# A change to a kernel

A Trainium2 kernel in raw Bass. Each change is traced through the code before it is run; then its result is given, and at the end why.

## The inputs

From the reference program:

~~~python
D_MODEL = 1024
BATCH = 1
SEQ = 256
DEPTH = 1
D_MIX = D_MODEL
C_CONV = D_MIX // 4
C_POOL = D_MIX // 4
C_ATTN = D_MIX - C_CONV - C_POOL
DIFF_HEADS = 4
DIFF_HEAD_DIM = C_ATTN // (2 * DIFF_HEADS)
CONV_WIDTH = 31
POOL_WINDOWS = (2, 4, 8, 16)
POOL_GROUP = C_POOL // len(POOL_WINDOWS)
N_IN = 2 * C_CONV + C_POOL + 3 * C_ATTN
N_EXPERT_GROUPS = 4
EXPERTS_PER_GROUP = 4
N_EXPERTS = N_EXPERT_GROUPS * EXPERTS_PER_GROUP
D_EXPERT = D_MODEL // 4
MOE_TOP_K = 2
ATTN_BLOCK = 128
NORM_EPS = 1e-6
DEPTH_2 = 2
HEAD_DIM = 64
A_Q_HEADS = 8
A_KV_HEADS = 2
WINDOW = 128
B_HEADS = 8
WIN_ROWS = 8
WIN_COLS = 16
QCOLS = 16
KCOLS = QCOLS + WIN_COLS
C_Q_HEADS = 8
C_KV_HEADS = 2
A_Q = A_Q_HEADS * HEAD_DIM
A_KV = A_KV_HEADS * HEAD_DIM
B_W = B_HEADS * HEAD_DIM
C_Q = C_Q_HEADS * HEAD_DIM
C_KV = C_KV_HEADS * HEAD_DIM
BRANCH_WIDTH = A_Q
N_BRANCH = 3
IN_SIZES = (A_Q, A_KV, A_KV, B_W, B_W, B_W, C_Q, C_KV, C_KV, N_BRANCH * D_MODEL)
D_FF = 2816
META = 16
BLOCK = 128
def setup_inputs(seed=0):
    out = dict(first_inputs(seed))
    for name, value in second_inputs(seed + 1).items():
        if name != "x":
            out[name + "_2"] = value
    return out
def setup_inputs(seed=0):
    import zlib
    import numpy as np
    out = dict(_drawn_inputs(seed))
    spreads = {}
    factors = {'conv_b': 3.695,
     'conv_ln_g': 4.726,
     'conv_ln_b': 7.047,
     'conv_pw_b': 3.74,
     'pool_scale': 3.844,
     'q_norm_g': 4.844,
     'k_norm_g': 4.341,
     'router_g_b': 8.0,
     'router_e_b': 8.0,
     'ffn1_norm_2': 6.122,
     'mix_norm_2': 8.0,
     'sink_a_2': 8.0,
     'rpb_b_2': 6.469,
     'qnorm_c_2': 8.0,
     'knorm_c_2': 8.0,
     'ffn2_norm_2': 6.295,
     'final_norm_2': 2.726}
    for name, (base, spread) in spreads.items():
        noise = np.random.default_rng([zlib.crc32(name.encode()), seed]).standard_normal(out[name].shape)
        drawn = base * np.exp(spread * noise) if base else spread * noise
        out[name] = __import__('jax').numpy.asarray(drawn.astype(out[name].dtype))
    for name, factor in factors.items():
        out[name] = (out[name] * factor).astype(out[name].dtype)
    return out
~~~

## The kernel

This version passes the check below. Parts that the changes do not touch are left out, as marked.

~~~python
from contextlib import ExitStack
import numpy as np
import concourse.bass as bass
from concourse import mybir
F32 = mybir.dt.float32
F32R = mybir.dt.float32r
I32 = mybir.dt.int32
ALU = mybir.AluOpType
ACT = mybir.ActivationFunctionType
AX = mybir.AxisListType
P = 128
D = 1024
KD = D // P
SEQ = 256
META = 16
L = SEQ + META
EPS = 1e-6
LAYERS = 2
HD = 64
# ... lines 20 to 29 left out
HALVES, HALF = 3, BLK * P // 2
# ... lines 31 to 37 left out
QKV_T, GATE_T = 24, 24
# ... lines 39 to 104 left out
M_ID, M_ONES = 0, P
M_SEL16 = 2 * P
# ... lines 107 to 112 left out
NM = M_MA + 3 * L
# ... lines 114 to 122 left out
    def enter(self, i, per, first=0):
# ... lines 124 to 127 left out
        n0, term, per, first = self.stack.pop()
        assert self.n - (n0 - first * per) == per, (self.n - (n0 - first * per), per)
        self.term, self.n = term, n0 + per * turns
def build(nc, stream, xT, cols, mats, b1mats, rpbz, u_rows, out):
    with ExitStack() as ctx:
        def sb(name, shape, dt=F32):
            return ctx.enter_context(nc.sbuf_tensor(name, shape, dt))
        def sem(name):
            return ctx.enter_context(nc.semaphore(name))
# ... lines 137 to 145 left out
        G = sb("G", [P, GATE_T, L])
        v_tok = sb("v_tok", [P, 3, 6 * P])
        S_all = sb("S_all", [P, 8 * ST])
        PT = sb("PT", [P, 1024 + 512])
        att = sb("att", [P, 44])
        biasB = sb("biasB", [P, 2, 2, L])
        rstd = sb("rstd", [P, L])
        col = sb("col", [P, NC])
        mat = sb("mat", [P, NM])
        small = sb("small", [P, 256])
        p_meta = sb("p_meta", [P, 2, 2, MV])
        router_w = sb("router_w", [P, KD, 20])
        PS = ctx.enter_context(nc.psum_tensor("PS", [P, 8, 512], F32))
        ident, ones = mat[:, M_ID:M_ID + P], mat[:, M_ONES:M_ONES + P]
        Gf = G[:, :, :].rearrange("p a b -> p (a b)")
        vstage = [Gf[:, 5 * L + VS * i:5 * L + VS * (i + 1)] for i in range(2)]
        acc, sq, ms = G[:, 20, :], G[:, 21, :], G[:, 22, :]
        half_acc, half_sq = G[:, 18, :], G[:, 19, :]
        zero = small[:, 1:2]
# ... lines 165 to 168 left out
        Y = Gf[:, 5440:5952].rearrange("p (i t) -> p i t", i=2)
        YC = Gf[:, 5952:6464].rearrange("p (i t) -> p i t", i=2)
# ... lines 171 to 177 left out
        PTf = PT[:, 0:816]
        S_sb = S_all[:, 0:6 * L].rearrange("p (b n t) -> p b n t", b=2, n=3)
        S4 = S_all[:, 0:8 * ST].rearrange("p (u b q t) -> p u b q t", u=2, b=2, q=2)
        Sm = G[:, 21, :]
        PT_b = [PT[:, 0:512], PT[:, 512:1024]]
        PT2 = PT[:, 1024:1536]
# ... lines 184 to 190 left out
        S_f = S_all[:, :]
        v_f = v_tok[:, :, :].rearrange("p a b -> p (a b)")
        v1 = v_f[:, 0:1024].rearrange("p (k c) -> p k c", k=2)
        late = mat[:, M_TAB:M_TAB + 7 * L]
        U4 = [v_f[:, 1024:1024 + 4 * TAP_T].rearrange("p (g t) -> p g t", g=4),
              late[:, 0:4 * TAP_T].rearrange("p (g t) -> p g t", g=4)]
        YS = late[:, 1136:1648].rearrange("p (i t) -> p i t", i=2)
# ... lines 198 to 205 stand in the diff
        qk_gain = small[:, 188:190]
        squares = qk[:, 0:KD, 0:SEQ]
        def router_cols(at, n):
            return S_f[:, 1664 + at:1664 + at + n]
        def swap_tile(k):
            return G[:, 10 + k, :]
# ... lines 212 to 224 left out
        squares_summed, rstd_done = sem("squares_summed"), sem("rstd_done")
# ... lines 226 to 240 left out
        bias_landed = [sem(f"bias_landed{i}") for i in range(2)]
        gate_sig, mixed_ready, mix_hi_done, mix_lo_done = (
            sem("gate_sig"), sem("mixed_ready"), sem("mix_hi_done"), sem("mix_lo_done"))
        setup_done = sem("setup_done")
        half_summed, ones_landed = sem("half_summed"), sem("ones_landed")
# ... lines 246 to 251 stand in the diff
        u_stored = [sem(f"u_stored{i}") for i in range(2)]
        taps_landed = [sem(f"taps_landed{i}") for i in range(2)]
        conv_gate, conv_input, conv_done = (
            sem("conv_gate"), sem("conv_input"), sem("conv_done"))
        conv_squared, conv_root, conv_act = sem("conv_squared"), sem("conv_root"), sem("conv_act")
# ... lines 257 to 264 left out
        lam_products, lam_exp, exp1_done, logits1_ready = (
            sem("lam_products"), sem("lam_exp"), sem("exp1_done"), sem("logits1_ready"))
# ... lines 267 to 277 left out
        def misc_bank(e):
            return 2 + MISC_AT[e] % 2
        def misc_uses(e):
            return MISC_AT[e] // 2 + 1
# ... lines 282 to 298 left out
        def pair_hi(act, l, p):
            act.wait_ge(pv_out, l * PAIRS + p + 1)
            act.activation(a_hi[:, p, 0:SEQ], PS[:, 7, 0:SEQ], ACT.Copy).then_inc(o_hi_done, 1)
        def m_out(a, m):
            return a[:, 4 * m:4 * m + 4, SEQ:L], PS[:, 6, 0:64].rearrange("p (t i) -> p t i", t=4)
        def m_hi(act, l, m):
            act.wait_ge(m_pv_out, l * 3 + m + 1)
            to, of = m_out(a_hi, m)
            act.activation(to, of, ACT.Copy).then_inc(m_hi_done, 1)
        def sig(act, ob, l, k, nt):
            j = BRANCH_ORDER[k][1] * KD + BRANCH_ORDER[k][0]
            act.wait_ge(out_free, ob + (FFN_UP + KD + QKV_T + j + 1))
            act.activation(G[:, j, 0:nt], G[:, j, 0:nt], ACT.Sigmoid).then_inc(gate_sig, 1)
        def B1S(hd, m, qt, k):
            off = (hd % 2) * 6 * P + m * 3 * P + qt * P
            return S_f[:, off:off + k]
# ... lines 315 to 318 left out
        def b1c(hd, c, n=1):
# ... lines 320 to 325 left out
        def m_lo(dve, l, m):
            dve.wait_ge(m_hi_done, l * 3 + m + 1)
            to, of = m_out(a_lo, m)
            dve.tensor_tensor(to, of, m_out(a_hi, m)[0].bitcast(F32), ALU.subtract).then_inc(m_lo_done, 1)
        @block.sync
        def _(sp):
            def load_x(i):
                sp.dma_start(h[:, 2 * i:2 * i + 2, :], xT[:, 2 * i:2 * i + 2, :]).then_inc(h_landed[i], 16)
            def load_half(n, part):
                at = part * HALF
# ... lines 336 to 350 left out
            sp.dma_start(mat[:, 0:M_SEL16], mats[:, 0:M_SEL16]).then_inc(ones_landed, 16)
# ... lines 352 to 356 left out
            sp.dma_start(mat[:, M_SEL16:M_TAB], mats[:, M_SEL16:M_TAB]).then_inc(consts_landed, 16)
# ... lines 358 to 391 left out
        def _(act):
            def split_hi(n, slot):
# ... lines 394 to 400 left out
                act.activation(w_hi[:, slot, :], raw[:, slot, :], ACT.Copy).then_inc(hi_done, 1)
            def norm_hi(v, m, o, n_tok=L):
                act.wait_ge(out_free, o + 1)
                act.activation(x_hi[:, m, 0:n_tok], h[:, m, 0:n_tok], ACT.Copy,
                               scale=col[:, bass.ds(C_G + v * KD + m, 1)]).then_inc(x_hi_done, 1)
            ff = Count()
            def ffn_up(c0, slot0, o, tiles, n_tok, one_split=False):
                def finish(b, f, k):
                    act.wait_ge(a_ready, ff.now + k)
                    act.activation(a_hi[:, bass.ds(f, 1), 0:n_tok], S_sb[:, b, 2:3, 0:n_tok], ACT.Copy)\
# ... lines 411 to 437 left out
            def half_split_hi(n, part):
                act.wait_ge(raw_landed[n] if part else half_landed[n], 16)
                act.activation(w_hi[:, n, part * HALF:(part + 1) * HALF], raw[:, n, part * HALF:(part + 1) * HALF], ACT.Copy)\
                   .then_inc(hi_done if part else half_hi, 1)
            def x_split_hi(i):
                act.wait_ge(h_landed[i], 16)
                for m in (2 * i, 2 * i + 1):
                    act.activation(x_hi[:, m, :], h[:, m, :], ACT.Copy,
                                   scale=col[:, C_G + m:C_G + m + 1]).then_inc(x_hi_done, 1)
# ... lines 447 to 453 stand in the diff
            x_split_hi(1)
            half_split_hi(0, 1)
            x_split_hi(2)
            x_split_hi(3)
            square_in(KD // 2)
# ... lines 459 to 464 stand in the diff
                act.wait_ge(chunk_used, c + 1)
                act.activation(qk[:, t, 0:SEQ], PS[:, c % 2, 0:SEQ], ACT.Copy).then_inc(qk_raw, 1)
                act.activation(head_sq[:, t % 4, :], PS[:, c % 2, 0:SEQ], ACT.Square).then_inc(in_free[c % 2], 1)
            def values_out(j):
                e = f"v{j}"
                act.wait_ge(misc_out, MISC_AT[e] + 1)
                act.activation(v1[:, :, 2 * j * P:2 * (j + 1) * P], PS[:, misc_bank(e), 0:512].rearrange("p (k c) -> p k c", k=2),
                               ACT.Copy).then_inc(misc_free[misc_bank(e) % 2], 1)
# ... lines 473 to 479 left out
            def probs1_out(hd):
                act.wait_ge(turned1_done, hd + 1)
                act.activation(probs1(hd), PS[:, pair_bank(hd, 1), 0:3 * P], ACT.Copy).then_inc(probs1_copied, 1)
# ... lines 483 to 489 left out
            def head_mix_hi(hd):
                act.wait_ge(o_turned, hd + 1)
                act.activation(a_hi[:, 4 + hd, 0:SEQ], PS[:, pair_bank(hd, 1), 0:SEQ], ACT.Copy,
# ... lines 493 to 497 left out
            def conv_out():
                e = "conv"
                act.wait_ge(misc_out, MISC_AT[e] + 1)
                for i in range(2):
                    ins = act.activation(Y[:, i, :], PS[:, misc_bank(e), i * SEQ:(i + 1) * SEQ], ACT.Identity,
                                         bias=col[:, C_CONVB + i:C_CONVB + i + 1])
                    if i == 0:
                        ins.then_inc(conv_done, 1)
                    else:
                        ins.then_inc(misc_free[misc_bank(e) % 2], 1)
            def conv_square():
                act.wait_ge(misc_free[misc_bank("conv_mean") % 2], misc_uses("conv_mean"))
                for i in range(2):
                    act.activation(YS[:, i, :], YC[:, i, :], ACT.Square).then_inc(conv_squared, 1)
            def conv_silu():
                act.wait_ge(misc_free[misc_bank("conv_spread") % 2], misc_uses("conv_spread"))
# ... lines 514 to 516 left out
            def conv_mix_hi():
                act.wait_ge(misc_out, MISC_AT["pointwise"] + 1)
                for i in range(2):
                    act.activation(a_hi[:, i, 0:SEQ], PS[:, misc_bank("pointwise"), i * SEQ:(i + 1) * SEQ], ACT.Identity,
                                   bias=col[:, C_PWB + i:C_PWB + i + 1]).then_inc(conv_hi, 1)
            def pool_mix_hi():
                act.wait_ge(pool_out, 1)
                for i in range(2):
                    act.activation(a_hi[:, 2 + i, 0:SEQ], pool_acc(i), ACT.Copy,
# ... lines 526 to 529 left out
            for c in range(IN1 + OUT1):
                if 0 < c <= IN1 and IN1_ORDER[c - 1][0] in "qk":
                    head_tile(c - 1)
                if c == 1:
                    half_split_hi(2, 0)
                    half_split_hi(2, 1)
# ... lines 536 to 541 stand in the diff
                if c == 7:
                    values_out(0)
                    exp1(0)
                if c in (8, 18):
                    if c == 18:
# ... lines 547 to 557 left out
                if c == 11:
                    o_square(1)
                if c == 13:
                    conv_out()
                if c == 14:
# ... lines 563 to 568 stand in the diff
                    values_out(1)
                    exp1(2)
                if c == 20:
                    probs1_out(2)
                if c == 21:
# ... lines 574 to 596 left out
            act.activation(gate_sel, col[0:48, C_SEL:C_SEL + 16], ACT.Copy)
            act.activation(router_cols(420, 1), zero, ACT.Exp)
            act.wait_ge(rstd_spread, 1)
            act.activation(rstd[:, 0:SEQ], PS[:, 7, 0:SEQ], ACT.Copy).then_inc(rstd_done, 1)
# ... lines 601 to 608 left out
            act.activation(gates_T, PS[0:48, 5, 0:SEQ], ACT.Copy).then_inc(gates_hi, 1)
            split_hi(IN1 + OUT1 + 5, (IN1 + OUT1 + 5) % RING)
            def gates_out(half):
                for e in range(4 * half, 4 * half + 4):
                    k = B1E["gates_cast", e]
                    act.wait_ge(aux_out, k + 1)
                    act.activation(gates_bc[:, 2 * e:2 * e + 2, :], PS[:, 4 + k % 4, 0:512].rearrange("p (u t) -> p u t", u=2),
                                   ACT.Copy).then_inc(aux_free, 1)
# ... lines 617 to 624 left out
            def final_gain(m):
                act.wait_ge(out_free, OUTS - KD + m + 1)
                if m == KD - 2:
                    act.activation(small[:, 112:113], zero, ACT.Sqrt)
                if m == KD - 1:
                    act.activation(S_sb[:, 0, 0, 0:SEQ], h[:, m, 0:SEQ], ACT.Square).then_inc(h_squared, 1)
                act.activation(qk[:, m, 0:SEQ], h[:, m, 0:SEQ], ACT.Copy,
                               scale=col[:, C_G + 8 * KD + m:C_G + 8 * KD + m + 1]).then_inc(final_gained, 1)
            for l in range(LAYERS):
# ... lines 634 to 640 left out
                def swap(k):
                    act.wait_ge(out_free, ob + (o + QKV_AT[SWAP_SOURCE[k]] + 1))
                    for g in range(4):
                        act.activation(swap_tile(k)[32 * g:32 * g + 32, :], qk[32 * (g ^ 1):32 * (g ^ 1) + 32, ROPE_TILES[k], :],
                                       ACT.Copy).then_inc(swapped, 1)
                for t, (kind, i) in enumerate(QKV_ORDER):
                    split_hi(cb + (c + t + AHEAD), (sl + c + t + AHEAD) % RING)
                    if kind in ("kC", "qC"):
                        e = 0 if kind == "kC" else 1 + i
                        act.wait_ge(out_free, ob + (o + t + 1))
                        act.activation(G[:, e, :], qk[:, R_OF[kind] + i, :], ACT.Square).then_inc(c_squared, 1)
                    if t in SWAP_AT:
                        swap(SWAP_AT[t])
                    if t == SQRT_AT:
                        act.wait_ge(aux_free, l * LAYER_A + (B1_AUX + SUMC_IN_LAYER + 1))
                        act.activation(G[0:10, 9, :], G[0:10, 8, :], ACT.Sqrt).then_inc(c_sqrt, 1)
# ... lines 657 to 664 left out
                def turned0(p):
                    act.wait_ge(turned0_out, l * PAIRS + p + 1)
                    act.activation(PT_b[0], PS[:, 6, 0:512], ACT.Copy).then_inc(probsT_act, 1)
# ... lines 668 to 677 left out
                def m_turned(m):
                    act.wait_ge(m_turned_out, l * 3 + m + 1)
                    if m == 1:
                        act.activation(PTm[MV:MV + META, 0:192], PS[0:META, 6, 0:192], ACT.Copy).then_inc(m_probsT, 2)
                        return
                    act.activation(PTm, PS[:, 6, 0:256], ACT.Copy).then_inc(m_probsT, 1)
                    act.activation(PTm2[MV:MV + META, :], PS[0:META, 6, 256:384], ACT.Copy).then_inc(m_probsT, 1)
# ... lines 685 to 688 left out
                def meta_queries(m):
                    if m == 2:
                        act.wait_ge(roped, l * 10 + 10)
                    act.activation(q_meta[:, m // 2, :].rearrange("p (t i) -> p t i", t=4),
                                   qk[:, (R_QA, None, R_QC)[m]:(R_QA, None, R_QC)[m] + 4, SEQ:L], ACT.Copy).then_inc(q_meta_done, 1)
# ... lines 694 to 727 left out
                done = 4
                def mixed_hi(m):
                    act.wait_ge(mixed_ready, l * KD + m + 1)
                    act.activation(a_hi[:, 12 + m, 0:nt], S_sb[:, m % 2, 0, 0:nt], ACT.Copy).then_inc(mix_hi_done, 1)
# ... lines 732 to 751 left out
            act.activation(small[:, 108:110], small[:, 106:108], ACT.Sqrt).then_inc(ms_rooted, 1)
        @block.tensor
        def _(pe):
# ... lines 755 to 767 left out
            def pe_out1(n, b, m, kt, first, last):
                slot = n % RING
                hi, lo = w_hi[:, slot, b * P:(b + 1) * P], w_lo[:, slot, b * P:(b + 1) * P]
                to, xh, xl = out1_acc(m), a_hi[:, kt, 0:SEQ], a_lo[:, kt, 0:SEQ]
# ... lines 772 to 786 left out
            def stat(v):
                b = aux_begin()
                pe.wait_ge(squares_summed, v + 1)
                aux_end(pe.matmul(PS[:, b, 0:L], ones, acc, start=True, stop=True))
            def ffn_up(cb, slot0, ob, bk0, tiles, n_tok, v=None, beside=None, ready=None, within=None, second=None):
                def turn(c, o, first, behind=None):
                    for s in range(4):
# ... lines 794 to 796 left out
                        if first and s == 0 and v is not None:
                            stat(v)
# ... lines 799 to 825 left out
            def misc(e):
                if misc_uses(e) > 1:
                    pe.wait_ge(misc_free[misc_bank(e) % 2], misc_uses(e) - 1)
                return misc_bank(e)
# ... lines 830 to 841 left out
                    mm = product(PS[:, c % 2, 0:SEQ], c % RING, kt, x_hi[:, kt, 0:SEQ], x_lo[:, kt, 0:SEQ], kt == 0, kt == KD - 1)
                mm.then_inc(chunk_used, 1)
            def first_stat():
                pe.wait_ge(ones_landed, 16)
                b = misc("stat")
# ... lines 847 to 858 stand in the diff
                    for kind in "qk":
# ... lines 860 to 883 stand in the diff
                for i in range(2):
                    c = IN1_AT["v", 2 * j + i]
                    pe.wait_ge(in_free[c % 2], in_bank_uses(c))
                for kt in range(2):
                    for i in range(2):
                        mm = pe.transpose(PS[:, b, kt * SEQ + i * P:kt * SEQ + (i + 1) * P], v_stage[:, i, kt * P:(kt + 1) * P], ident)
                mm.then_inc(misc_out, 1)
            def scores1(hd):
# ... lines 892 to 894 left out
                for qt in range(2):
                    k = (qt + 1) * P
                    for m in range(2):
                        r = 64 * m
                        mm = pe.matmul(PS[:, pair_bank(hd, m), qt * P:qt * P + k], qk[r:r + 64, 2 * hd, qt * P:(qt + 1) * P],
                                       qk[r:r + 64, 2 * hd + 1, 0:k], start=True, stop=True, skip_group_check=True)
                mm.then_inc(scores1_out, 1)
            def turn1(hd):
                pe.wait_ge(probs1_mixed, 2 * (hd + 1))
                b = pair_bank(hd, 1)
                pe.transpose(PS[:, b, 0:P], B1S(hd, 0, 0, P), ident)
                pe.transpose(PS[:, b, P:2 * P], B1S(hd, 0, 1, P), ident)
                mm = pe.transpose(PS[:, b, 2 * P:3 * P], B1S(hd, 0, 1, SEQ)[:, P:2 * P], ident)
                mm.then_inc(turned1_done, 1)
            def pv1(hd):
                pe.wait_ge(probs1_copied, hd + 1)
                e = f"v{hd // 2}"
                pe.wait_ge(misc_free[misc_bank(e) % 2], misc_uses(e))
                b = pair_bank(hd, 0)
                for qt in range(2):
                    for kt in range(qt + 1):
                        o = P * (kt + 1) if qt else 0
                        mm = pe.matmul(PS[:, b, qt * P:(qt + 1) * P], probs1(hd)[:, o:o + P],
                                       v1[:, kt, hd * P:(hd + 1) * P], start=(kt == 0), stop=(kt == qt), skip_group_check=True)
                mm.then_inc(pv1_out, 1)
            def o_turn(hd):
                pe.wait_ge(o_scaled, hd // 2 + 1)
                for qt in range(2):
                    mm = pe.transpose(PS[:, pair_bank(hd, 1), qt * P:(qt + 1) * P], o_tok[hd % 2][:, qt * P:(qt + 1) * P], ident)
                mm.then_inc(o_turned, 1)
            def conv():
                b = misc("conv")
                pe.wait_ge(conv_w_landed, 16)
                for i in range(2):
                    pe.wait_ge(taps_landed[i], 4 * 16)
                    for j in range(TAPS):
                        for g in range(4):
                            mm = pe.matmul(PS[32 * g:32 * g + 32, b, i * SEQ:(i + 1) * SEQ], conv_w[:, i, g, j, :],
                                           U4[i][:, g, 4 * j:4 * j + SEQ], start=(j == 0), stop=(j == TAPS - 1), skip_group_check=True)
                mm.then_inc(misc_out, 1)
            def conv_mean():
                b = misc("conv_mean")
                pe.wait_ge(conv_done, 1)
                pe.matmul(PS[:, b, 0:SEQ], ones, Y[:, 0, :], start=True, stop=False)
                pe.wait_ge(misc_free[misc_bank("conv") % 2], misc_uses("conv"))
                pe.matmul(PS[:, b, 0:SEQ], ones, Y[:, 1, :], start=False, stop=True).then_inc(misc_out, 1)
            def conv_var():
# ... lines 942 to 947 left out
                mm.then_inc(misc_out, 1)
            def conv_spread():
# ... lines 950 to 954 left out
                mm.then_inc(misc_out, 1)
            def pointwise():
# ... lines 957 to 963 left out
                mm.then_inc(misc_out, 1)
# ... lines 965 to 1031 left out
            for x, kt in enumerate(KEYS_A):
# ... lines 1033 to 1035 left out
                for m in (2, 3, 6, 7, 0, 4, 1, 5):
                    if x == 0 and m < 2:
                        pe.wait_ge(misc_free[m], len(MISC) // 2)
# ... lines 1039 to 1078 left out
            def router_end():
# ... lines 1080 to 1083 left out
                for u in range(2):
                    pe.matmul(PS[:, b, 64 + 2 * u:66 + 2 * u], acc[:, u * P:(u + 1) * P], ones[:, 0:2], start=False, stop=False,
                              skip_group_check=True)
# ... lines 1087 to 1302 left out
            for u in range(2):
                pe.matmul(PS[:, b, 2 * u:2 * u + 2], acc[:, u * P:(u + 1) * P], ones[:, 0:2], start=(u == 0), stop=False,
                          skip_group_check=True)
# ... lines 1306 to 1311 left out
            for u in range(2):
                mm = pe.matmul(PS[:, b, 2 * u:2 * u + 2], S_sb[:, 0, 0, u * P:(u + 1) * P], ones[:, 0:2], start=False, stop=True,
                               skip_group_check=True)
# ... lines 1315 to 1323 left out
        def _(dve):
            st = Count()
            ax = Count()
            def step(ins):
                ins.then_inc(dve_step, st.up())
                dve.wait_ge(dve_step, st.now)
# ... lines 1330 to 1340 left out
            def inverse_root(x, y, done, k, t0=None, t1=None):
                n, r = x.shape[1], x.shape[0]
                if t0 is None:
                    t0, t1 = G[0:r, 21, 0:n], G[0:r, 23, 0:n]
                    dve.wait_ge(aux_free, ax.now)
                step(dve.tensor_scalar(t0.bitcast(I32), x.bitcast(I32), 1, None, ALU.logical_shift_right))
                step(dve.tensor_scalar(y.bitcast(I32), t0.bitcast(I32), -1.0, float(0x5F3759DF), ALU.mult, ALU.add))
                for i in range(3):
                    step(dve.tensor_tensor(t0, y, y, ALU.mult))
                    step(dve.scalar_tensor_tensor(t1, t0, -0.5, x, ALU.mult, ALU.mult))
                    ins = dve.scalar_tensor_tensor(y, t1, 1.5, y, ALU.add, ALU.mult)
                    if i < 2 or done is None:
                        step(ins)
                    else:
                        ins.then_inc(done, k)
            def mean_square(v):
                b = aux_bank()
                dve.tensor_scalar(ms, PS[:, b, 0:L], 1.0 / D, EPS, ALU.mult, ALU.add).then_inc(aux_free, ax.up())
                inverse_root(ms, rstd[:, :], rstd_done, 1)
                dve.wait_ge(rstd_done, v + 1)
            def residual(v, m, o, bk, coef, n_tok):
                dve.scalar_tensor_tensor(h[:, m, 0:n_tok], PS[:, bk, 0:n_tok], coef, h[:, m, 0:n_tok],
                                         ALU.mult, ALU.add).then_inc(out_free, 1)
# ... lines 1364 to 1367 left out
            def ffn_up(cb, slot0, ob, bk0, tiles, n_tok, v=None, experts=None, one_split=False, beside=None):
# ... lines 1369 to 1372 left out
                def turn(c, o, i, first):
                    f = i * 2
                    for s in range(4):
# ... lines 1376 to 1386 left out
                        if s % 2 == 0:
                            if first and s == 0 and experts == 0:
                                dve.wait_ge(rstd_done, 2)
                            dve.tensor_tensor(S_sb[:, b, 0, 0:n_tok], ps, rstd[:, 0:n_tok], ALU.mult).then_inc(out_free, 1)
# ... lines 1391 to 1421 left out
            dve.memset(S_f[:, 0:384], 1.0).then_inc(warm_ready, 1)
            dve.memset(small[:, :], 0.0).then_inc(dve_step, st.up())
            dve.wait_ge(dve_step, st.now)
            step(dve.memset(small[:, 12:36], 1.0))
            step(dve.memset(U[:, :, 0:CONVW - 1], 0.0))
            step(dve.memset(U[:, :, CONVW - 1 + SEQ:], 0.0))
            dve.memset(zero, 0.0).then_inc(setup_done, 1)
            dve.wait_ge(cols_landed, 16)
            def half_split_lo(n, part):
                at = part * HALF
                dve.wait_ge(hi_done if part else half_hi, n + 1)
                dve.tensor_tensor(w_lo[:, n, at:at + HALF], raw[:, n, at:at + HALF], w_hi[:, n, at:at + HALF].bitcast(F32),
# ... lines 1434 to 1447 left out
            for m in range(KD // 2 + 1, KD):
                dve.wait_ge(x_squared, m - KD // 2 + 1)
                ins = dve.tensor_tensor(half_acc, in_squares[:, m - 1, :] if m == KD // 2 + 1 else half_acc, in_squares[:, m, :], ALU.add)
                if m < KD - 1:
                    step(ins)
                else:
                    ins.then_inc(half_summed, 1)
            lam_in = col[0:64, C_LAM:C_LAM + 4].rearrange("p (a b) -> p a b", a=2)
            dve.tensor_tensor(small[0:64, 38:40].unsqueeze(2), lam_in[:, :, 0:1], lam_in[:, :, 1:2], ALU.mult)\
               .then_inc(lam_products, 1)
            def misc(e):
                dve.wait_ge(misc_out, MISC_AT[e] + 1)
# ... lines 1460 to 1471 stand in the diff
                dve.tensor_tensor(to, PS[:, c % 2, 0:SEQ], rstd[:, 0:SEQ], ALU.mult).then_inc(in_free[c % 2], 1)
            def head_roots(j):
                e = f"sum{j}"
# ... lines 1475 to 1490 stand in the diff
                dve.wait_ge(qk_raw, 2 * hd + 2)
                for x in range(2):
                    t = 2 * hd + x
                    dve.scalar_tensor_tensor(qk[:, t, 0:SEQ], qk[:, t, 0:SEQ], col[:, C_QN1 + x:C_QN1 + x + 1],
                                             PS[:, b, x * SEQ:(x + 1) * SEQ], ALU.mult, ALU.mult).then_inc(qk_scaled, 1)
                dve.wait_ge(qk_scaled, 2 * hd + 2)
                misc_read(e, dve.tensor_copy(small[0:1, 93:94], small[0:1, 94:95]))
            def logits(hd):
# ... lines 1499 to 1501 left out
                for m in range(2):
                    b = pair_bank(hd, m)
                    for qt in range(2):
                        k, e = (qt + 1) * P, 2 * m + qt
                        dve.tensor_tensor_reduce(B1S(hd, m, qt, k), PS[:, b, qt * P:qt * P + k], alibi[:, hd, qt, 0:k],
                                                 -0.125, 3.0e38, ALU.add, ALU.min, b1c(hd, e)).then_inc(logits1_ready, 1)
            def mix_probs(hd):
                dve.wait_ge(exp1_done, 4 * (hd + 1))
                step(dve.reciprocal(b1c(hd, 8, 4), b1c(hd, 4, 4)))
                step(dve.tensor_scalar(b1c(hd, 10, 2), b1c(hd, 10, 2), lam, None, ALU.mult))
# ... lines 1512 to 1519 left out
            def o_norms(j):
                dve.wait_ge(o_squared, 4 * j + 4)
                s4 = o_ssq[:, 4 * j:4 * j + 4]
                step(dve.tensor_scalar(s4, s4, 1.0 / (P * keep), EPS / keep, ALU.mult, ALU.add))
                inverse_root(s4, o_rs[:, 4 * j:4 * j + 4], None, 0, root0[:, 0:4], root1[:, 0:4])
                both = S_f[:, 1536:1536 + 2 * SEQ].rearrange("p (h q t) -> p h q t", h=2, q=2)
                out = PS[:, 4:8, 0:SEQ].rearrange("p (h m) (q t) -> p h m q t", h=2, q=2)[:, :, 0, :, :]
                scale = o_rs[:, 4 * j:4 * j + 4].rearrange("p (h q) -> p h q", h=2).unsqueeze(3).to_broadcast([P, 2, 2, P])
# ... lines 1528 to 1532 left out
            def conv_centre():
                e = "conv_mean"
                b = misc(e)
                for i in range(2):
                    ins = dve.scalar_tensor_tensor(YC[:, i, :], PS[:, b, 0:SEQ], -1.0 / 256, Y[:, i, :], ALU.mult, ALU.add)
                    if i == 0:
                        step(ins)
                    else:
                        misc_read(e, ins)
            def conv_roots():
                e = "conv_var"
                b = misc(e)
                misc_read(e, dve.tensor_scalar(conv_ms.unsqueeze(2), PS[:, b, 0:4].rearrange("p (u x) -> p u x", u=2)[:, :, 0:1],
                                               1.0 / 256, EPS, ALU.mult, ALU.add))
                dve.wait_ge(misc_free[misc_bank(e) % 2], misc_uses(e))
                inverse_root(conv_ms, conv_rs, conv_root, 1, root0[:, 0:2], root1[:, 0:2])
            def conv_scale():
                e = "conv_spread"
                b = misc(e)
                for i in range(2):
                    ins = dve.tensor_tensor(YC[:, i, :], YC[:, i, :], PS[:, b, 0:SEQ], ALU.mult)
# ... lines 1554 to 1557 left out
            def conv_mix_lo():
# ... lines 1559 to 1561 left out
                for i in range(2):
                    dve.scalar_tensor_tensor(a_lo[:, i, 0:SEQ], PS[:, b, i * SEQ:(i + 1) * SEQ], col[:, C_PWB + i:C_PWB + i + 1],
                                             a_hi[:, i, 0:SEQ].bitcast(F32), ALU.add, ALU.subtract).then_inc(conv_lo, 1)
# ... lines 1565 to 1572 left out
            def out1_tile(m):
# ... lines 1574 to 1577 left out
                dve.scalar_tensor_tensor(h[:, m, 0:SEQ], out1_acc(m), 1.0, h[:, m, 0:SEQ], ALU.mult, ALU.add).then_inc(out_free, 1)
                dve.wait_ge(out_free, m + 1)
            for c in range(IN1 + OUT1):
# ... lines 1581 to 1595 left out
                if c == 6:
                    head_scale(0)
                    head_scale(1)
                    dve.wait_ge(lam_exp, 2)
# ... lines 1600 to 1728 left out
            for l in range(LAYERS):
# ... lines 1730 to 1738 left out
                def rope(k):
                    swap_there(k)
                    dve.tensor_tensor(swap_tile(k), swap_tile(k), mat[:, M_TAB + L:M_TAB + 2 * L], ALU.mult).then_inc(swap_scaled, 1)
                for t, (kind, i) in enumerate(QKV_ORDER):
# ... lines 1743 to 1750 left out
                    if kind == "qB":
                        dve.scalar_tensor_tensor(dst, ps, 0.125, rstd[:, 0:n], ALU.mult, ALU.mult).then_inc(out_free, 1)
                    elif kind == "v":
                        step(dve.tensor_tensor(dst, ps, rstd[:, 0:n], ALU.mult))
                        dve.tensor_copy(vstage[i % 2][:, L:VS].rearrange("p (r k) -> p r k", r=2),
                                        dst[:, SEQ:L].unsqueeze(1).to_broadcast([P, 2, META])).then_inc(out_free, 1)
                    else:
                        dve.tensor_tensor(dst, ps, rstd[:, 0:n], ALU.mult).then_inc(out_free, 1)
                    for k in ROPE_AT.get(t, []):
                        rope(k)
                    if t == ROOT_AT:
                        x, y, t0, t1 = (G[0:10, i, :] for i in (8, 9, 21, 23))
# ... lines 1763 to 1766 left out
                        dve.scalar_tensor_tensor(y, t1, 1.5, y, ALU.add, ALU.mult).then_inc(c_rstd, 1)
# ... lines 1768 to 1811 left out
                def m_logits(m):
# ... lines 1813 to 1824 left out
                    for b in range(2):
                        r = 32 * b
                        ins = dve.tensor_tensor(Sm[r:r + META, 0:64].rearrange("p (t k) -> p t k", t=4),
# ... lines 1828 to 1831 left out
                        else:
                            ins.then_inc(m_logits_ready, 1)
                def rden_pair(p):
# ... lines 1835 to 1841 left out
                    dve.reciprocal(denp[:, i:i + 4], total[:, i:i + 4]).then_inc(rden_ready, 1)
                def m_rden(m):
# ... lines 1844 to 1846 left out
                    if m == 1:
                        step(dve.tensor_reduce(summ[0:48, :], Sm[0:48, 0:64].rearrange("p (t k) -> p t k", t=4), AX.X, ALU.add))
                        dve.reciprocal(denm[0:48, :], summ[0:48, :]).then_inc(m_rden_ready, 1)
                    else:
                        dve.reciprocal(denm[:, 0:1], summ[:, 0:1]).then_inc(m_rden_ready, 1)
# ... lines 1852 to 1855 left out
                def gate_out(j):
# ... lines 1857 to 1861 left out
                    dve.tensor_tensor(G[:, j, 0:nt], PS[:, j % 2, 0:nt], rstd[:, 0:nt], ALU.mult).then_inc(out_free, 1)
# ... lines 1863 to 1930 left out
            dve.tensor_scalar(ms_t.unsqueeze(2), PS[:, b, 0:4].rearrange("p (u x) -> p u x", u=2)[:, :, 0:1], 1.0 / D, EPS,
                              ALU.mult, ALU.add).then_inc(ms_ready, 1)
            ax.up()
            t0, t1 = small[:, 108:110], small[:, 110:112]
# ... lines 1935 to 1938 left out
            dve.scalar_tensor_tensor(rs_t, t1, 1.5, rs_t, ALU.add, ALU.mult).then_inc(rs_ready, 1)
            dve.wait_ge(aux_out, ax.now + 1)
            b = 4 + ax.n % 4
            for m, n in OUT_PIECES:
                dve.wait_ge(final_gained, m + n)
                to = qk[:, m:m + n, 0:SEQ]
                dve.tensor_tensor(to, to, PS[:, b, 0:SEQ].unsqueeze(1).to_broadcast([P, n, SEQ]), ALU.mult).then_inc(out_ready, 1)
        @block.gpsimd
        def _(pool):
            st = Count()
            def step(ins):
                ins.then_inc(pool_step, st.up())
                pool.wait_ge(pool_step, st.now)
            def sum_squares(o, n=KD):
                for m in range(n):
# ... lines 1954 to 1959 left out
                    ins = pool.tensor_tensor(acc, acc, sq, ALU.add)
                    if m < n - 1:
                        step(ins)
                    else:
                        ins.then_inc(squares_summed, 1)
            pool.wait_ge(setup_done, 1)
            pool.wait_ge(cols_landed, 16)
            for m in range(KD // 2):
# ... lines 1968 to 1973 left out
                ins = pool.tensor_tensor(acc, acc, sq, ALU.add)
                if m < KD // 2 - 1:
                    step(ins)
                else:
                    ins.then_inc(squares_summed, 1)
            pool.wait_ge(router_cols_landed, 16)
            pool.tensor_tensor(router_w[:, :, :], col[:, C_RW:C_RW + KD * 20].rearrange("p (k c) -> p k c", k=KD),
                               col[:, C_G + KD:C_G + 2 * KD].unsqueeze(2).to_broadcast([P, KD, 20]), ALU.mult).then_inc(router_w_ready, 1)
# ... lines 1982 to 2003 left out
            for m in range(1, KD - 1):
                pool.wait_ge(h_squared, m + 1)
                ins = pool.tensor_tensor(acc[:, 0:SEQ], squares[:, 0, :] if m == 1 else acc[:, 0:SEQ], squares[:, m, :], ALU.add)
                if m < KD - 2:
                    step(ins)
                else:
                    ins.then_inc(squares_summed, 1)
            sum_squares(B1_OUTS - KD)
            pool.wait_ge(tables_landed, 16)
            for l in range(LAYERS):
# ... lines 2014 to 2016 left out
                def turn_tile(k):
# ... lines 2018 to 2023 left out
                    pool.tensor_tensor(qk[:, r, :], qk[:, r, :], swap_tile(k), ALU.add).then_inc(roped, 1)
# ... lines 2025 to 2047 left out
                for m in range(KD):
                    total = S_sb[:, m % 2, 0, 0:nt]
                    for n in (1, 2):
                        pool.wait_ge(out_free, ro + (BRANCH_AT[m, n] + 1))
                        ins = pool.tensor_tensor(total, total, S_sb[:, m % 2, n, 0:nt], ALU.add)
                        if n == 1:
                            step(ins)
                        else:
                            ins.then_inc(mixed_ready, 1)
# ... lines 2057 to 2080 left out
    row = np.where(t >= 0, t // 64, -1).astype(np.float32)
# ... lines 2082 to 2099 left out
    row, column = tq // 64, tq % 64
# ... lines 2101 to 2112 left out
    for hd in range(HEADS1):
# ... lines 2114 to 2122 left out
def kernel(**inputs):
# ... lines 2124 to 2128 left out
    at = 0
# ... lines 2130 to 2226 left out
~~~

## The check

Each version is built for the chip and then run in the instruction-level simulator with its race detector on. The run must end, and the outputs must be finite and agree with the reference within bounds. A version can fail by a data race, a semaphore race, a deadlock, NaN or inf, wrong values, a read of memory that it has not written, or a refusal by the build. The simulator fills memory that was never written with NaN and refuses most reads of bytes that still belong to an earlier tile.

## Change 1, to the kernel above

~~~diff
--- before.py
+++ after.py
@@ -198,8 +198,8 @@
         pool_w = late[:, 1648:1904].rearrange("p (i c) -> p i c", i=2)
         head_sq = S_f[:, 0:4 * SEQ].rearrange("p (j t) -> p j t", j=4)
         o_tok = [S_f[:, 1536 + SEQ * i:1536 + SEQ * (i + 1)] for i in range(2)]
-        eps_ms, lam_sum, lam_e, lam = small[:, 96:98], small[:, 98:100], small[:, 100:102], small[:, 102:103]
-        head_ms, head_rs = small[:, 104:120], small[:, 120:136]
+        lam_sum, lam_e, lam = small[:, 98:100], small[:, 100:102], small[:, 102:103]
+        head_ms, head_rs, head_t0, head_t1, eps_row = (PT[:, i * SEQ:(i + 1) * SEQ] for i in range(5))
         root0, root1 = small[:, 136:152], small[:, 152:168]
         o_ssq, o_rs = small[:, 168:176], small[:, 176:184]
         conv_ms, conv_rs = small[:, 184:186], small[:, 186:188]
@@ -246,6 +246,8 @@
         in_free = [sem(f"in_free{i}") for i in range(2)]
         misc_out, misc_free = sem("misc_out"), [sem(f"misc_free{i}") for i in range(2)]
         qk_raw, head_root, qk_scaled = sem("qk_raw"), sem("head_root"), sem("qk_scaled")
+        first_ms, first_sqrt, head_meaned, head_sqrt = (
+            sem("first_ms"), sem("first_sqrt"), sem("head_meaned"), sem("head_sqrt"))
         scores1_out, turned1_done, probs1_copied, pv1_out = (
             sem("scores1_out"), sem("turned1_done"), sem("probs1_copied"), sem("pv1_out"))
         probs1_mixed, o_squared, o_scaled, o_turned = sem("probs1_mixed"), sem("o_squared"), sem("o_scaled"), sem("o_turned")
@@ -447,7 +449,7 @@
             def square_in(m):
                 act.activation(in_squares[:, m, :], h[:, m, :], ACT.Square).then_inc(x_squared, 1)
             act.wait_ge(warm_ready, 1)
-            act.activation(S_f[:, 384:385], S_f[:, 0:1], ACT.Copy)
+            act.activation(S_f[:, 384:385], S_f[:, 0:1], ACT.Sqrt)
             act.wait_ge(cols_landed, 16)
             x_split_hi(0)
             half_split_hi(0, 0)
@@ -459,6 +461,9 @@
             for n in range(1, 2):
                 half_split_hi(n, 0)
                 half_split_hi(n, 1)
+            def head_root_of(j):
+                act.wait_ge(head_meaned, j + 1)
+                act.activation(head_rs, head_ms, ACT.Sqrt).then_inc(head_sqrt, 1)
             def head_tile(c):
                 kind, i = IN1_ORDER[c]
                 t = 2 * i + (kind == "k")
@@ -536,6 +541,13 @@
                     for m in range(KD // 2 + 1, KD):
                         square_in(m)
                     split_hi(AHEAD, AHEAD)
+                if c == 3:
+                    act.wait_ge(first_ms, 1)
+                    act.activation(rstd[:, :], ms, ACT.Sqrt).then_inc(first_sqrt, 1)
+                if c == 5:
+                    head_root_of(0)
+                if c == 15:
+                    head_root_of(1)
                 if c == 6:
                     act.wait_ge(lam_exp, 1)
                     act.activation(lam_e, lam_sum, ACT.Exp).then_inc(lam_exp, 1)
@@ -563,6 +575,7 @@
                     head_mix_hi(0)
                     head_mix_hi(1)
                     conv_square()
+                    act.activation(small[:, 96:97], zero, ACT.Sqrt)
                 if c == 16:
                     conv_silu()
                 if c == 17:
@@ -847,12 +860,7 @@
                 pe.wait_ge(squares_summed, 1)
                 pe.matmul(PS[:, b, 0:L], ones, acc, start=True, stop=False, skip_group_check=True)
                 pe.wait_ge(half_summed, 1)
-                pe.matmul(PS[:, b, 0:L], ones, half_acc, start=False, stop=True, skip_group_check=True)
-                for u in range(2):
-                    to = PS[:, b, L + 2 * u:L + 2 * u + 2]
-                    pe.matmul(to, acc[:, u * P:(u + 1) * P], ones[:, 0:2], start=True, stop=False, skip_group_check=True)
-                    mm = pe.matmul(to, half_acc[:, u * P:(u + 1) * P], ones[:, 0:2], start=False, stop=True, skip_group_check=True)
-                mm.then_inc(misc_out, 1)
+                pe.matmul(PS[:, b, 0:L], ones, half_acc, start=False, stop=True, skip_group_check=True).then_inc(misc_out, 1)
             def head_sums(j):
                 b = misc(f"sum{j}")
                 for i in (2 * j, 2 * j + 1):
@@ -860,24 +868,20 @@
                         c = IN1_AT[kind, i]
                         pe.wait_ge(in_free[c % 2], in_bank_uses(c))
                 for t in range(4):
-                    for u in range(2):
-                        at = 8 * u + 2 * t
-                        mm = pe.matmul(PS[:, b, at:at + 2], head_sq[:, t, u * P:(u + 1) * P], mat[:, M_SEL16:M_SEL16 + 2],
-                                       start=True, stop=True, skip_group_check=True)
+                    mm = pe.matmul(PS[32 * t:32 * t + 32, b, 0:SEQ], mat[:, M_SEL16:M_SEL16 + 32], head_sq[:, t, :],
+                                   start=True, stop=True, skip_group_check=True)
                 if j == 0:
                     pe.wait_ge(lam_products, 1)
-                    mm = pe.matmul(PS[:, b, 32:34], ones[0:64, :], small[0:64, 38:40], start=True, stop=True, skip_group_check=True)
+                    mm = pe.matmul(PS[:, b, SEQ:SEQ + 2], ones[0:64, :], small[0:64, 38:40], start=True, stop=True, skip_group_check=True)
                 mm.then_inc(misc_out, 1)
             def head_spread(hd):
                 b = misc(f"spread{hd}")
                 pe.wait_ge(head_root, hd // 2 + 1)
                 for x in range(2):
-                    for u in range(2):
-                        for m in range(2):
-                            at = 8 * u + 4 * (hd % 2) + 2 * x + m
-                            mm = pe.matmul(PS[64 * m:64 * m + 64, b, x * SEQ + u * P:x * SEQ + (u + 1) * P],
-                                           head_rs[:, at:at + 1].to_broadcast([P, 64]), ident, start=True, stop=True,
-                                           skip_group_check=True)
+                    r = 32 * (2 * (hd % 2) + x)
+                    for m in range(2):
+                        mm = pe.matmul(PS[64 * m:64 * m + 64, b, x * SEQ:(x + 1) * SEQ], ident[r:r + 4, r + m:r + m + 1].to_broadcast([4, 64]),
+                                       head_rs[r:r + 4, :], start=True, stop=True, skip_group_check=True)
                 mm.then_inc(misc_out, 1)
             def values_turn(j):
                 b = misc(f"v{j}")
@@ -1460,12 +1464,18 @@
                 return misc_bank(e)
             def misc_read(e, ins):
                 ins.then_inc(misc_free[misc_bank(e) % 2], 1)
+            def sqrt_root(x, y, t0, t1, rooted, k, done):
+                dve.wait_ge(rooted, k)
+                step(dve.reciprocal(y, y))
+                step(dve.tensor_tensor(t0, y, y, ALU.mult))
+                step(dve.scalar_tensor_tensor(t1, t0, -0.5, x, ALU.mult, ALU.mult))
+                dve.scalar_tensor_tensor(y, t1, 1.5, y, ALU.add, ALU.mult).then_inc(done, 1)
             def first_mean_square():
                 b = misc("stat")
-                step(dve.tensor_scalar(ms, PS[:, b, 0:L], 1.0 / D, EPS, ALU.mult, ALU.add))
-                misc_read("stat", dve.tensor_scalar(eps_ms.unsqueeze(2), PS[:, b, L:L + 4].rearrange("p (u x) -> p u x", u=2)[:, :, 0:1],
-                                                    EPS / D, EPS * EPS, ALU.mult, ALU.add))
-                inverse_root(ms, rstd[:, :], rstd_done, 1, G[:, 21, :], G[:, 23, :])
+                dve.tensor_scalar(ms, PS[:, b, 0:L], 1.0 / D, EPS, ALU.mult, ALU.add).then_inc(first_ms, 1)
+                dve.wait_ge(first_ms, 1)
+                misc_read("stat", dve.tensor_scalar(eps_row, ms[:, 0:SEQ], EPS, None, ALU.mult))
+                sqrt_root(ms, rstd[:, :], G[:, 21, :], G[:, 23, :], first_sqrt, 1, rstd_done)
                 dve.wait_ge(rstd_done, 1)
             def in_tile(c, to):
                 dve.wait_ge(chunk_used, c + 1)
@@ -1475,16 +1485,12 @@
                 b = misc(e)
                 if j == 0:
                     dve.wait_ge(misc_free[misc_bank("stat") % 2], misc_uses("stat"))
-                    dve.tensor_copy(lam_sum, PS[:, b, 32:34]).then_inc(lam_exp, 1)
-                for u in range(2):
-                    ins = dve.tensor_scalar(head_ms[:, 8 * u:8 * u + 8], PS[:, b, 8 * u:8 * u + 8], 1.0 / HD, eps_ms[:, u:u + 1],
-                                            ALU.mult, ALU.add)
-                    if u == 0:
-                        step(ins)
-                    else:
-                        misc_read(e, ins)
-                dve.wait_ge(misc_free[misc_bank(e) % 2], misc_uses(e))
-                inverse_root(head_ms, head_rs, head_root, 1, root0, root1)
+                    dve.tensor_copy(lam_sum, PS[:, b, SEQ:SEQ + 2]).then_inc(lam_exp, 1)
+                    dve.wait_ge(lam_exp, 1)
+                dve.scalar_tensor_tensor(head_ms, PS[:, b, 0:SEQ], 1.0 / HD, eps_row, ALU.mult, ALU.add).then_inc(head_meaned, 1)
+                dve.wait_ge(head_meaned, j + 1)
+                misc_read(e, dve.tensor_copy(small[0:1, 93:94], small[0:1, 94:95]))
+                sqrt_root(head_ms, head_rs, head_t0, head_t1, head_sqrt, j + 1, head_root)
             def head_scale(hd):
                 e = f"spread{hd}"
                 b = misc(e)
~~~

### Trace

1. The diff, in order.
- Views: `eps_ms` goes. `head_ms`, `head_rs`, `head_t0`, `head_t1` and `eps_row` become five 256-column slices of `PT`.
- Four new semaphores: `first_ms`, `first_sqrt`, `head_meaned`, `head_sqrt`.
- ACT: the warm-up becomes Sqrt, `head_root_of` is added, Sqrt work comes at c == 3, 5 and 15, and a dummy Sqrt goes into `small[:, 96:97]`.
- PE: `first_stat` loses its L..L+4 matmuls, `head_sums` writes four 32-row strips, and `head_spread` uses K=4 selectors.
- DVE: `sqrt_root` is added, and `first_mean_square` and `head_roots` are rewritten.

2. Space and shapes. `PT` is [P, 1536] and the slices end at 5*256 = 1280. They are 0:256 ms, 256:512 rs, 512:768 t0, 768:1024 t1 and 1024:1280 eps. No allocation grows. Columns 96, 97 and 104..135 of `small` lose their former head users. The printed later uses of 106..112 belong to the end of the kernel.

3. Who else touches `PT` early? `PT_b` serves the layer loop in the printed lines. The definition of `probs1(hd)` is left out, as is the place of `alibi`. `eps_row` must survive from the stat until the second `head_roots`. No printed line writes columns 1024:1280 in that interval.

4. First statistic. PE closes the two-matmul group in bank b columns 0:272 and increments `misc_out`. DVE writes `ms`, incrementing `first_ms` to 1, and waits for it. ACT waits for `first_ms` at 1, writes `rstd` and increments `first_sqrt` to 1. DVE writes `eps_row` from `ms` while ACT reads `ms`, so both only read. Is the bank released too early? The `misc_free` increment sits on an instruction issued after the wait on `first_ms`, so the only PSUM read has completed. `sqrt_root` waits for `first_sqrt` before its reciprocal of `rstd`, and each later read follows a `step`. The final write increments `rstd_done`, which is awaited.

5. Values of the first root. With y = 1/sqrt(x), one Newton step y(1.5 - 0.5 x y²) is the right formula. `eps_row` = EPS*(sum/D + EPS), equal to the old sum*EPS/D + EPS². The layout changes from tokens on partitions to tokens on columns, so the spread has to agree with that.

6. `head_sums(0)`. For t = 0..3 the outputs are partitions 0:32, 32:64, 64:96 and 96:128, columns 0:256, with K=128 and M=32. All 128 rows are written, so DVE's full-height read is of written bytes. The lambda matmul goes to columns 256:258 with start set. The Trainium skill page on PSUM says this clears only bits, not data, and the strip groups are already complete. DVE copies `PS[:, b, SEQ:SEQ + 2]`, which matches. `lam_exp` goes to 1, then ACT's exp takes it to 2. The added DVE wait for 1 cannot be satisfied by ACT's increment alone, since ACT waits for 1 first.

7. Selector columns 2..31. The old code read two columns from `M_SEL16`; the new one reads 32, inside the region loaded by `mat[:, M_SEL16:M_TAB]`. The host contents are left out. Rows 32t+2 and 32t+3 enter the spread with weight zero, so they must be finite. With zero or nonnegative selectors, `head_ms` there is at least EPS*ms, positive, and the square root is finite. Nothing printed suggests negative entries.

8. `head_roots`. `head_ms` is written and increments `head_meaned` to j+1. DVE waits, then releases the bank through the small copy, so the PSUM read is finished. ACT waits for j+1, writes `head_rs` and increments `head_sqrt`. DVE finishes and increments `head_root`. Each counter has one incrementer and rises one per j.

9. Reuse at j = 1. Could ACT overwrite `head_rs` while PE reads it for heads 0 and 1? `head_scale(0)` and `head_scale(1)` stand at DVE c == 6 and wait for the spreads' `misc_out`. Printed order puts the second root's work at ACT c == 15, and its `head_meaned` value 2 comes from DVE after those waits. The same chain protects `head_t1` from its earlier final read.

10. `head_spread`. For hd = 0, r = 0 and 32; for hd = 1 or 3, r = 64 and 96. Output[p, t] = sum over k of ident[r+k, r+m]*head_rs[r+k, t] = head_rs[r+m, t], on partitions 64m..64m+63. Strip 2*(hd%2)+x holds tile t = 2hd+x modulo 4, matching `head_sq[:, t % 4, :]`. Shapes are lhsT [4, 64], rhs [4, 256], output [64, 256], two outputs across 512 columns, one bank. Start partitions 0/32/64/96 are the ones the Trainium skill page on TensorE lists. `ident` landed with `ones`.

11. Do x = 0 and x = 1 collide? They use different row strips (0 and 32, or 64 and 96) and write the same bank and the same quadrants, at columns 0:256 and 256:512, with no wait between. The Trainium skill page on PSUM warns that different row tiles may not write one bank at once, and that hardware reports it. The bytes are disjoint, and all four matmuls are on one in-order queue. Whether the simulator's detector models that case within one engine is not shown. This remains a real risk and cannot be closed. `scores1`, in contrast, puts its row halves in different banks.

12. Deadlock. At c == 3 ACT has done `head_tile(2)` and the later input squares, whose block stands just before it. `half_summed` can follow, then the stat. At c == 5 ACT has issued `head_tile(3)`, so tiles up to 3 have been freed for the first sum. ACT c == 6 already needed `lam_exp`, which comes from the same `head_roots(0)`, so waiting one iteration earlier needs only that PE issue the sum by about chunk 5. At c == 15 the place of the second sum is left out. The dummy Sqrt beside `conv_square` prepares for that slot. No cycle appears in the printed lines.

13. Remaining ACT work. The warm Sqrt reads S_f[:, 0:1], memset to 1.0 and guarded by `warm_ready`. The dummy reads `zero` and writes a column with no other printed user. Both are harmless.

14. Weighing. Algebra, counters and reuse all close. The riskiest new access is the pair of row strips writing one bank in `head_spread`; disjoint bytes and PE queue order are what cover it, short of the hardware warning. The unseen places of `probs1` and the second sum are lesser risks. The forecast is that the version passes, with a bank conflict as the leading alternative.

Verdict before the run: it passes the check (chance of passing: 71 in 100).

### Result

The version failed with a data race.

~~~text
PsumBankConflict: PSUM bank conflict (core 0): PE WRITE(PS) and the earlier PE WRITE(PS) both use PSUM bank 2, partitions 0-31, and nothing orders them: the earlier instruction is PE instruction #159 and engine PE is only synchronized with PE instructions through #134. PSUM collision: two Tensor Engine matmuls from different row tiles (stationary operands at SBUF partitions 0 and 32, tiling mode 32x64) write the same PSUM bank quadrant (partitions 0-63 and 0-63) without ordering. The PE array runs different row tiles of one tiling mode concurrently; on trn2 this is NRT error 1004 (PSUM_COLLISION) at 4 or more fp32 columns per matmul and silently wrong sums at 1-2 columns.
Prior Instruction I-2779 :  PE Matmult wait:S[head_root]>=1 out=[dt.float32@PS_set+1024:[[4096, 64], [1, 256]]] in=[dt.float32@PT_set+256:[[1536, 4], [1, 256]], dt.float32@mat_set:[[2457, 4], [0, 64]]] start_tensor_calc=True stop_tensor_calc=True tile_size=(32, 64) tile_position=(0, 0) 
Current Instruction I-2781 :  PE Matmult out=[dt.float32@PS_set+1280:[[4096, 64], [1, 256]]] in=[dt.float32@PT_set+49408:[[1536, 4], [1, 256]], dt.float32@mat_set+78656:[[2457, 4], [0, 64]]] start_tensor_calc=True stop_tensor_calc=True tile_size=(32, 64) tile_position=(32, 0) 
~~~

## Trying a fix

Step 11 found it: in `head_spread(0)`, I-2779 (x = 0, row 0) and I-2781 (x = 1, `r` = 32) both write bank 2, partitions 0-63. Queue order does not separate row tiles, so x = 1 must wait until x = 0 completes; `ident[r:r + 4, ...]` set this off.

~~~diff
--- before.py
+++ after.py
@@ -249,4 +249,5 @@
         first_ms, first_sqrt, head_meaned, head_sqrt = (
             sem("first_ms"), sem("first_sqrt"), sem("head_meaned"), sem("head_sqrt"))
+        spread_rows = sem("spread_rows")
         scores1_out, turned1_done, probs1_copied, pv1_out = (
             sem("scores1_out"), sem("turned1_done"), sem("probs1_copied"), sem("pv1_out"))
@@ -880,7 +881,11 @@
                 for x in range(2):
                     r = 32 * (2 * (hd % 2) + x)
+                    if x == 1:
+                        pe.wait_ge(spread_rows, 2 * (hd + 1))
                     for m in range(2):
                         mm = pe.matmul(PS[64 * m:64 * m + 64, b, x * SEQ:(x + 1) * SEQ], ident[r:r + 4, r + m:r + m + 1].to_broadcast([4, 64]),
                                        head_rs[r:r + 4, :], start=True, stop=True, skip_group_check=True)
+                        if x == 0:
+                            mm.then_inc(spread_rows, 1)
                 mm.then_inc(misc_out, 1)
             def values_turn(j):
~~~

Each head adds two increments, one per x = 0 matmul, and waits for 2, 4, 6 and 8 before x = 1, so the two row tiles never overlap; bank reuse already waits on `misc_free`. The wait depends only on earlier PE work and cannot deadlock. One more semaphore should fit. The larger risks are hidden ones: left-out users of `PT` and the unseen selector columns. A pass is favoured. Chance of passing: 72 in 100.

The patched version passed the check.

The pass confirms that the wait on `spread_rows` orders the two row tiles; the patched version was not run on a chip. It cures the fault and keeps the four-row operands, giving up the overlap of x = 0 with x = 1 in each head. The second increment alone would do, since matmuls complete in program order. The feared trouble with `PT` and the selector columns did not appear in this run. No other printed place needs the same mend.

## Why change 1 failed

The deciding rule is on the Trainium skill's PSUM page and again in the message: different row tiles may not write one bank and quadrant at the same time, whichever columns they write. The replaced code read `head_rs[:, at:at + 1].to_broadcast([P, 64])`, 128 rows, so no second row tile existed.

A chip would be harmed: at 256 fp32 columns the skill page and the message give error 1004 (not run on a chip).

The trace in hindsight. Step 11 found the exact pair and cited the skill's warning, then left it as a risk, because the bytes are disjoint and "all four matmuls are on one in-order queue". Step 14 let "disjoint bytes and PE queue order" cover it. Neither does: the skill's TensorE page shows matmuls of different row tiles running concurrently, about 4 ns apart, although they start and complete in program order. The printed slices, r = 0 and 32 with one `b` and partitions `64 * m` to `64 * m + 63`, with no wait between them, settle it before the run.

The doubt whether the detector "models that case" was no ground for a pass. Step 11's own contrast, `scores1` with `pair_bank(hd, m)`, showed row halves being kept in separate banks.

Step 10 is right that the start partitions are legal, but it did not say that they are also what select the two row tiles.

To carry over. When a change narrows a matmul's contraction to partition slices starting at different multiples of 32, check that matmuls from different row tiles of one tiling mode never write the same PSUM bank and quadrant without a wait or an explicit drain between them. Disjoint columns and the shared TensorE queue do not separate them.
